# A change to a kernel

A Trainium2 kernel in Tile for eight cores. Each change is traced through the code before it is run; then its result is given, and at the end why.

## The inputs

From the reference program:

~~~python
D_MODEL = 1024
BATCH = 1
SEQ = 1024
DEPTH = 2
N_A = DEPTH // 2
N_B = DEPTH - N_A
HEAD_DIM = 64
MIX_WIDTH = D_MODEL
MEM_LEN = 256
MEM_HEADS = 4
MEM_WIDTH = MEM_HEADS * HEAD_DIM
MAIN_WIDTH = MIX_WIDTH - MEM_WIDTH
POOL_WINDOWS = (2, 4, 8, 16)
POOL_GROUPS = len(POOL_WINDOWS)
POOL_GROUP_DIM = MAIN_WIDTH // POOL_GROUPS
SWA_Q_HEADS = MAIN_WIDTH // HEAD_DIM
SWA_KV_HEADS = 4
SWA_GROUP = SWA_Q_HEADS // SWA_KV_HEADS
KV_WIDTH = 2 * SWA_KV_HEADS * HEAD_DIM
MEM_KV_WIDTH = 2 * MEM_WIDTH
WINDOW = 128
BLOCK = 128
D_FF = 4 * D_MODEL
EPS = 1e-6
kernel_name = "yoco_pool_swa_sink_hybrid"
_drawn_inputs = setup_float32
def setup_float32(seed: int = 0) -> dict:
    key = jax.random.key(0)
    ks = jax.random.split(key, 20)
    f32 = jnp.float32
    def nrm(k, shape, scale):
        return jax.random.normal(k, shape, f32) * scale
    def gain(k, shape):
        return 1.0 + 0.02 * jax.random.normal(k, shape, f32)
    return {
        "x": nrm(ks[0], (BATCH, SEQ, D_MODEL), 1.0),
        "mem": nrm(ks[1], (BATCH, MEM_LEN, D_MODEL), 1.0),
        "norm_mix": gain(ks[2], (DEPTH, D_MODEL)),
        "w_in": nrm(ks[3], (DEPTH, D_MODEL, MIX_WIDTH), D_MODEL ** -0.5),
        "pool_w": nrm(ks[4], (N_A, POOL_GROUPS, POOL_GROUP_DIM, POOL_GROUP_DIM), POOL_GROUP_DIM ** -0.5),
        "pool_scale": gain(ks[5], (N_A, MAIN_WIDTH)),
        "kv_norm": gain(ks[6], (D_MODEL,)),
        "w_kv": nrm(ks[7], (D_MODEL, KV_WIDTH), D_MODEL ** -0.5),
        "k_norm": gain(ks[8], (HEAD_DIM,)),
        "q_norm": gain(ks[9], (N_B, HEAD_DIM)),
        "sinks": nrm(ks[10], (N_B, SWA_Q_HEADS), 0.5),
        "mem_norm": gain(ks[11], (DEPTH, D_MODEL)),
        "w_mem_kv": nrm(ks[12], (DEPTH, D_MODEL, MEM_KV_WIDTH), D_MODEL ** -0.5),
        "mem_q_norm": gain(ks[13], (DEPTH, HEAD_DIM)),
        "mem_k_norm": gain(ks[14], (DEPTH, HEAD_DIM)),
        "w_out": nrm(ks[15], (DEPTH, MIX_WIDTH, D_MODEL), MIX_WIDTH ** -0.5),
        "norm_mlp": gain(ks[16], (DEPTH, D_MODEL)),
        "w_up": nrm(ks[17], (DEPTH, D_MODEL, D_FF), D_MODEL ** -0.5),
        "w_down": nrm(ks[18], (DEPTH, D_FF, D_MODEL), D_FF ** -0.5),
    }
def setup_float32(seed=0):
    import zlib
    import numpy as np
    out = dict(_drawn_inputs(seed))
    spreads = {}
    factors = {'norm_mix': 3.985,
     'pool_scale': 4.198,
     'kv_norm': 8.0,
     'k_norm': 8.0,
     'q_norm': 8.0,
     'sinks': 200.0,
     'mem_norm': 8.0,
     'mem_q_norm': 8.0,
     'mem_k_norm': 8.0,
     'norm_mlp': 2.696}
    for name, (base, spread) in spreads.items():
        noise = np.random.default_rng([zlib.crc32(name.encode()), seed]).standard_normal(out[name].shape)
        drawn = base * np.exp(spread * noise) if base else spread * noise
        out[name] = __import__('jax').numpy.asarray(drawn.astype(out[name].dtype))
    for name, factor in factors.items():
        out[name] = (out[name] * factor).astype(out[name].dtype)
    return out
def setup_inputs():
    return {k: jnp.asarray(v).astype(jnp.bfloat16) for k, v in setup_float32(0).items()}
~~~

## The kernel

This version passes the check below. Parts that the changes do not touch are left out, as marked.

~~~python
from contextlib import ExitStack
from concourse import bass, mybir
from concourse.libnrt import PhysicalAddress
from concourse.replica_groups import get_dma_mask_from_physical, logical_to_physical_core_id
F32 = mybir.dt.float32
F16 = mybir.dt.float16
BF = mybir.dt.bfloat16
ACT = mybir.ActivationFunctionType
OP = mybir.AluOpType
AX = mybir.AxisListType
EPS = 1e-6
NEG = -1.0e30
def input_shard_spec():
    return {
        "w_up": (None, None, "hbm"),
        "w_down": (None, "hbm", None),
        "pool_w": (None, "hbm", None, None),
        "pool_scale": (None, "hbm"),
        "sinks": (None, "hbm"),
    }
def kernel(tc, ins, outs):
    with ExitStack() as es:
        _body(tc, ins, outs, es)
def _body(tc, ins, outs, es):
    nc = tc.nc
    pe, dve, act, gp, sp = nc.tensor, nc.vector, nc.scalar, nc.gpsimd, nc.sync
    out = outs[0]
    cst = es.enter_context(tc.sbuf_pool(name="cst", bufs=1))
    wts = es.enter_context(tc.sbuf_pool(name="wts", bufs=1))
    per = es.enter_context(tc.sbuf_pool(name="per", bufs=1))
    wk = es.enter_context(tc.sbuf_pool(name="wk", bufs=2))
    ps = es.enter_context(tc.psum_pool(name="ps", bufs=2))
    def mm_ps(name):
        return ps.tile([128, 512], F32, name=name, tag="mm", bufs=6)
    def at_ps(name):
        return ps.tile([128, 512], F32, name=name, tag="mm", bufs=6)
    def tr_ps(name):
        return ps.tile([128, 8, 128], F16, name=name, tag="tr", bufs=2)
# ... lines 39 to 41 left out
    recvs = {(k, b, n): per.tile([128, 512], F16, name=f"rc_{k}{b}{n}") for k in "od" for b in (1, 0) for n in (0, 1)}
    kvp = [per.tile([128, 512], F16, name=f"kvp{i}") for i in range(3)]
    gat = [per.tile([128, 3, 1024], BF, name=f"gat{b}") for b in range(2)]
    NX = 21
    slot = [0]
    wi = [wts.tile([128, 8, 384], BF, name="wi0", tag="wi"), None]
    wq = [wts.tile([128, 8, 128], BF, name="wq0", tag="wq"), None]
    wmk = [wts.tile([128, 8, 2, 128], BF, name="wmk0", tag="wmk0"), wts.tile([128, 8, 2, 128], BF, name="wmk1")]
    wo = [wts.tile([128, 4, 1024], BF, name="wo0", tag="wo"), None]
    wb = wts.tile([128, 4, 384], BF, name="wb")
    grow = cst.tile([32, 128], BF, name="grow")
    grow2 = cst.tile([70, 128], BF, name="grow2")
    G_MIX, G_MEM = (0, 8), (16, 24)
    G_MLP, G_KV, G_PS, G_MQ, G_MK, G_Q, G_K = (32, 40), 48, 56, 96, 98, 100, 101
    act.dma_start(out=grow[0:16, :], in_=ins["norm_mix"][:, :].rearrange("l (c p) -> (l c) p", p=128))
    act.dma_start(out=grow[16:32, :], in_=ins["mem_norm"][:, :].rearrange("l (c p) -> (l c) p", p=128))
    xs = [per.tile([128, 1024], BF, name=f"x{b}", tag=f"xk{b}") for b in range(2)]
    xh = per.tile([16, 1024], BF, name="xh", tag="fin0")
    mem_sb = [per.tile([128, 1024], BF, name=f"mem{c}", tag=f"z{c}") for c in range(2)]
    x = ins["x"]
    for c in range(2):
        act.dma_start(out=mem_sb[c][:], in_=ins["mem"][0, 128 * c:128 * c + 128, :])
    for b in (1, 0):
        sp.dma_start(out=xs[b][:], in_=x[0, bass.ds(g_ * 256 + 128 * b, 128), :])
    sp.dma_start(out=xh[:], in_=x[0, bass.ds((g_ * 256 + 1008) % 1024, 16), :])
    ids = cst.tile([128, 8], F32, name="ids")
    gp.iota(ids[:], [[1, 8]], base=0, channel_multiplier=0, allow_small_or_imprecise_dtypes=True)
    par = cst.tile([128, 4, 2], F32, name="par")
    gp.iota(par[:], [[0, 4], [1, 2]], base=0, channel_multiplier=0, allow_small_or_imprecise_dtypes=True)
    idc = cst.tile([128, 2], F32, name="idc")
    eps = cst.tile([128, 1], F32, name="eps")
    gp.memset(eps[:], EPS)
    ident = cst.tile([128, 128], F16, name="ident")
    gp.memset(ident[:], 1.0)
    gp.affine_select(out=ident[:], in_=ident[:], pattern=[[-1, 128]], compare_op=OP.is_equal, fill=0.0,
                     base=0, channel_multiplier=1)
    identb = cst.tile([128, 128], BF, name="identb")
    gp.tensor_copy(out=identb[:], in_=ident[:])
    gp.tensor_copy(out=idc[:, 0:1], in_=ids[:, bass.ds(pid, 1)])
    gp.tensor_copy(out=idc[:, 1:2], in_=par[:].rearrange("p a b -> p (a b)")[:, bass.ds(pid, 1)])
    iot = cst.tile([128, 128], F32, name="iot")
    gp.iota(iot[:], [[1, 128]], base=0, channel_multiplier=-1, allow_small_or_imprecise_dtypes=True)
    tok1 = cst.tile([128, 16], F32, name="tok1")
    gp.iota(tok1[:], [[1, 16]], base=1, channel_multiplier=0, allow_small_or_imprecise_dtypes=True)
    gp.memset(grow2[0:64, :], 0.0)
    gp.memset(wb[:], 0.0)
    act.preload_act_table_set("natural_log_exp_and_others")
    inflight = []
    ahead = [8]
    def load(out_, in_):
        depth = ahead[0]
        d = sp.dma_start(out=out_, in_=in_)
        inflight.append(d)
        if len(inflight) > depth:
            tc.add_manual_dep(d.ins, inflight[-1 - depth].ins.name,
                              mybir.DependencyInfo(mybir.DependencyClass.Sync, mybir.DependencyReason.DATA),
                              reason="bounded queue ahead of the exchanges")
    def load_wi(l):
        v = ins["w_in"][l].rearrange("(c p) n -> p c n", p=128)
        if l == 0:
            load(wi[l][:], v[:, :, bass.ds(t_ * 384, 384)])
        else:
            wi[1] = wts.tile([128, 8, 384], BF, name="wi1", tag="wi")
            wq[1] = wts.tile([128, 8, 128], BF, name="wq1", tag="wq")
            for i in range(3):
                for a in range(2):
                    load(wi[1][:, :, 128 * i + 64 * a:128 * i + 64 * a + 64], v[:, :, bass.ds(t_ * 384 + 192 * a + 64 * i, 64)])
        load(wq[l][:], v[:, :, bass.ds(t_ * 128 + 768, 128)])
    def load_pair_cols(dst, src):
        v = src.rearrange("(c p) n -> p c n", p=128)
        for a in range(2):
            load(dst[:, :, a, :], v[:, :, bass.ds(t_ * 128 + 256 * a, 128)])
    def load_wo(l):
        v = ins["w_out"][l]
        if l == 1:
            wo[1] = wts.tile([128, 4, 1024], BF, name="wo1", tag="wo")
        if l == 0:
            load(wo[l][:, 0:3, :], v[bass.ds(t_ * 384, 384), :].rearrange("(c p) n -> p c n", p=128))
        else:
            for a in range(2):
                load(wo[l][64 * a:64 * a + 64, 0:3, :], v[bass.ds(t_ * 384 + 192 * a, 192), :].rearrange("(c p) n -> p c n", p=64))
        load(wo[l][:, 3, :], v[bass.ds(t_ * 128 + 768, 128), :])
    wu = [[None] * 8, [None] * 8]
    wd = [[None] * 8, [None] * 8]
    def load_up(l):
        v = ins["w_up"][l].rearrange("(c p) n -> p c n", p=128)
        for i in range(8):
            wu[l][i] = wts.tile([128, 8, 256], BF, name=f"wu{l}_{i}", tag=f"wu{i}")
            load(wu[l][i][:], v[:, :, 256 * i:256 * i + 256])
    def load_down(l):
        v = ins["w_down"][l].rearrange("(i c p) n -> i p c n", p=128, c=2)
        for i in range(8):
            wd[l][i] = wts.tile([128, 2, 1024], BF, name=f"wd{l}_{i}", tag=f"wd{i}")
            load(wd[l][i][:], v[i])
    load_wi(0)
    load_pair_cols(wmk[0], ins["w_mem_kv"][0])
    pw = ins["pool_w"][0]
    load(wb[:, 0, 0:192], pw[0, 0:128, :])
    load(wb[0:64, 1, 0:192], pw[0, 128:192, :])
    load(wb[64:128, 2, 192:384], pw[1, 0:64, :])
    load(wb[:, 3, 192:384], pw[1, 64:192, :])
    load_wo(0)
    ahead[0] = 3
    load_up(0)
    load_down(0)
    load_pair_cols(wmk[1], ins["w_mem_kv"][1])
    coll = []
    def xchg(dst, src, step, exp_ns=1500):
        i = slot[0]
        slot[0] += 1
        for arm in tc.SwitchCoreId([mybir.EngineType.Pool], n=128):
            L = arm.logical
# ... lines 154 to 162 left out
    def gather(b, n, src):
        i = slot[0]
        slot[0] += 1
        for arm in tc.SwitchCoreId([mybir.EngineType.Pool], n=128):
            L = arm.logical
# ... lines 168 to 174 left out
            if r == 0:
                tot = sum(get_dma_mask_from_physical(logical_to_physical_core_id(base + q), tgt).bit_count()
                          for q in range(2 + n, 8, 2))
                coll[0].wait_inc(coll[0].sems[i], tot, acquire=[gat[b][:, :, 512 * n:512 * n + 512]], expected_ns=2000)
    gc1 = cst.tile([128, 32], F32, name="gc1")
    gc2 = cst.tile([128, 70], F32, name="gc2")
    kg = cst.tile([128, 3], F32, name="kg")
    def gain_tables():
        dve.tensor_copy(out=grow2[64:70, 64:128], in_=grow2[64:70, 0:64])
        gt2_ps = ps.tile([128, 128], BF, name="gt2_ps", tag="tr", bufs=2)
        pe.transpose(gt2_ps[:, 0:70], grow2[:], identb[0:70, 0:70])
        dve.tensor_copy(out=gc2[:], in_=gt2_ps[:, 0:70])
        dve.scalar_tensor_tensor(out=kg[:, 0:2], in0=gcol(G_MQ, 2), scalar=0.125, in1=gcol(G_MK, 2),
                                 op0=OP.mult, op1=OP.mult)
        dve.scalar_tensor_tensor(out=kg[:, 2:3], in0=gcol(G_Q, 1), scalar=0.125, in1=gcol(G_K, 1),
                                 op0=OP.mult, op1=OP.mult)
    def gcol(base, cnt):
        return gc1[:, base:base + cnt] if base < 32 else gc2[:, base - 32:base - 32 + cnt]
    def gb(base, n=128, cnt=8):
        return gcol(base, cnt).unsqueeze(2).to_broadcast([128, cnt, n])
    def small(name, n=1):
        return wk.tile([128, n], F32, name=name, tag=name, bufs=4)
    uid = [0]
    def keep(n=1):
        uid[0] += 1
        return cst.tile([128, n], F32, name=f"k{uid[0]}")
    class Stats:
        def __init__(self, n=128):
            self.n, self.ss, self.t = n, keep(2), {}
        def half(self, src, i):
            n = self.n
            junk = wk.tile([128, 512], BF, name="junk", tag="junk", bufs=1)
            act.activation(out=junk[0:n, :], in_=src[:, 512 * i:512 * i + 512], func=ACT.Square, scale=1.0 / 32,
                           accum_out=self.ss[0:n, i:i + 1])
        def close(self):
            n = self.n
            ms, ln = self.t["ms"], self.t["ln"] = keep(), keep()
            dve.tensor_tensor(out=ms[0:n, :], in0=self.ss[0:n, 0:1], in1=self.ss[0:n, 1:2], op=OP.add)
            act.activation(out=ln[0:n, :], in_=ms[0:n, :], func=ACT.Ln, bias=eps[0:n, :])
        def need(self, *keys):
            n, ln = self.n, self.t["ln"]
            for key in keys:
                t = self.t[key] = keep()
                if key == "rs":
                    act.activation(out=t[0:n, :], in_=ln[0:n, :], func=ACT.Exp, scale=-0.5)
                elif key == "rs2":
                    act.activation(out=t[0:n, :], in_=ln[0:n, :], func=ACT.Exp, scale=-1.0)
                elif key == "nhl":
                    dve.tensor_scalar(out=t[0:n, :], in0=ln[0:n, :], scalar1=-0.5, scalar2=None, op0=OP.mult)
                elif key == "dg":
                    et = small("et")
                    dve.tensor_scalar(out=et[:], in0=self.t["ms"][:], scalar1=EPS, scalar2=EPS, op0=OP.add, op1=OP.mult)
                    t = self.t[key] = wk.tile([128, 128], BF, name="dg", tag="dg", bufs=3)
                    dve.tensor_scalar(out=t[:], in0=ident[:], scalar1=et[:], scalar2=None, op0=OP.mult)
        def __getitem__(self, key):
            return self.t[key][0:self.n, :]
    class Transposer:
        def __init__(self, src, n, idn):
            self.src, self.n, self.idn, self.tp = src, n, idn, [None, None]
        def pe(self, hf):
            n = self.n
            tp = self.tp[hf] = ps.tile([128, 4, 128], self.src.dtype, name="tp", tag="tr", bufs=2)
            for c in range(4):
                k = 4 * hf + c
                pe.transpose(tp[:, c, 0:n], self.src[0:n, 128 * k:128 * k + 128], self.idn[0:n, 0:n])
        def evac(self, hf, dst, g0):
            dve.tensor_tensor(out=dst[:, 4 * hf:4 * hf + 4, :], in0=self.tp[hf][:, :, 0:self.n],
                              in1=gb(g0 + 4 * hf, self.n, 4), op=OP.mult)
    def proj_T(dst_ps, wfn, xT, tsl):
        for c in range(8):
            pe.matmul(dst_ps, wfn(c), xT[:, c, tsl], start=(c == 0), stop=(c == 7))
    class KeyNorm:
        def __init__(self, kps, sts, col, dst):
            self.kps, self.sts, self.col, self.dst, self.n = kps, sts, col, dst, 128 * len(sts)
        def square(self):
            self.sq = wk.tile([128, 256], BF, name="ksq", tag="ksq")
            act.activation(out=self.sq[:, 0:self.n], in_=self.kps, func=ACT.Square)
        def mean(self):
            self.mp = mm_ps("ms_ps")
            for i, st in enumerate(self.sts):
                sl = slice(128 * i, 128 * i + 128)
                pe.matmul(self.mp[:, sl], bdo[:], self.sq[:, sl], start=True, stop=False)
                pe.matmul(self.mp[:, sl], onesb[:], st.t["dg"][:], start=False, stop=True)
        def rsqrt(self):
            n = self.n
            self.rk = wk.tile([128, 256], F32, name="rk", tag="rk")
            act.activation(out=self.rk[:, 0:n], in_=self.mp[:, 0:n], func=ACT.Ln)
            act.activation(out=self.rk[:, 0:n], in_=self.rk[:, 0:n], func=ACT.Exp, scale=-0.5)
        def apply(self):
            for a in range(2):
                pr = slice(64 * a, 64 * a + 64)
                dve.scalar_tensor_tensor(out=self.dst[pr, a, :], in0=self.kps[pr], scalar=kg[pr, self.col:self.col + 1],
                                         in1=self.rk[pr, 0:self.n], op0=OP.mult, op1=OP.mult)
    def halves(ap):
        return ap.rearrange("p (x y) -> p x y", y=64)[:, ::3, :]
    class Queries:
        def __init__(self, nt, st):
            self.nt, self.st, self.qps = nt, st, mm_ps("q_ps")
        def proj(self, i, wfn, xT):
            proj_T(self.qps[:, 128 * i:128 * i + 128], wfn, xT, slice(0, 128))
        def evac(self):
            n = 128 * self.nt
            self.qT = wk.tile([128, 512], F16, name="qT", tag="qT", bufs=3)
            act.copy(out=self.qT[:, 0:n], in_=self.qps[:, 0:n])
            self.sq = wk.tile([128, 512], BF, name="qsq", tag="qsq")
            dve.tensor_tensor(out=self.sq[:, 0:n], in0=self.qps[:, 0:n], in1=self.qT[:, 0:n], op=OP.mult)
        def mean(self):
            self.sp = mm_ps("st_ps")
            for i in range(self.nt):
                pe.matmul(self.sp[:, 2 * i:2 * i + 2], self.sq[:, 128 * i:128 * i + 128], hones[:], start=True, stop=True)
        def rsqrt(self):
            n = 2 * self.nt
            self.rq = keep(8)
            act.activation(out=self.rq[:, 0:n], in_=self.sp[:, 0:n], func=ACT.Ln, scale=self.st["rs2"], bias=eps[:])
            act.activation(out=self.rq[:, 0:n], in_=self.rq[:, 0:n], func=ACT.Exp, scale=-0.5, bias=self.st["nhl"])
    class Unit:
        def finish_p(self):
            dve.reciprocal(out=self.sm[:], in_=self.sm[:])
            for a in range(2):
                dve.tensor_scalar(out=self.e[:, a, 0:256], in0=self.e[:, a, 0:256], scalar1=self.sm[:, a:a + 1],
                                  scalar2=None, op0=OP.mult)
        def turn(self):
            self.tp = ps.tile([128, 4, 128], F16, name="ptp", tag="tr", bufs=2)
            for a in range(2):
                for c in range(2):
                    pe.transpose(self.tp[:, 2 * a + c, :], self.e[:, a, 128 * c:128 * c + 128], ident[:])
        def turn_evac(self):
            self.pT = wk.tile([128, 4, 128], F16, name="pT", tag="pT", bufs=3)
            act.copy(out=self.pT[:], in_=self.tp[:])
        def pv(self):
            self.o = mm_ps("o_ps")
            for k in range(4):
                a, c = k // 2, k % 2
                pe.matmul(self.o[:, 0:128], self.values(c, a), self.pT[:, k, :], start=(k == 0), stop=(k == 3))
        def out(self):
            dve.tensor_copy(out=self.dst, in_=self.o[:, 0:128])
    class MemUnit(Unit):
        def __init__(self, l, q, tile_, dst):
            self.l, self.q, self.t, self.dst = l, q, tile_, dst
        def values(self, c, a):
            return mvp[self.l][:, c, 128 * a:128 * a + 128]
        def scores(self):
            self.s = mm_ps("s_ps")
            pe.matmul(self.s[:], self.q.qT[:, 128 * self.t:128 * self.t + 128],
                      mkp[self.l][:].rearrange("p a m -> p (a m)"), start=True, stop=True)
        def logits(self):
            self.s3 = self.s[:].rearrange("p (a m) -> p a m", a=2)
            mx = small("mmx", 2)
            dve.tensor_reduce(out=mx[:], in_=self.s3, axis=AX.X, op=OP.max)
            self.nb = small("mnb", 2)
            dve.scalar_tensor_tensor(out=self.nb[:], in0=mx[:], scalar=-1.0, in1=self.q.rq[:, 2 * self.t:2 * self.t + 2],
                                     op0=OP.mult, op1=OP.mult)
        def exps(self):
            self.e = wk.tile([128, 2, 260], F16, name="se", tag="se", bufs=3)
            self.sm = small("ssm", 2)
            for a in range(2):
                h_ = 2 * self.t + a
                act.activation(out=self.e[:, a, 0:256], in_=self.s3[:, a, :], func=ACT.Exp, scale=self.q.rq[:, h_:h_ + 1],
                               bias=self.nb[:, a:a + 1], accum_out=self.sm[:, a:a + 1])
    sbt = [per.tile([128, 2, 260], F32, name=f"sbt{i}") for i in range(3)]
    class SwaUnit(Unit):
        def __init__(self, b, i, q, dst):
            self.b, self.i, self.q, self.dst = b, i, q, dst
        def values(self, c, a):
            return kvp[self.b + c][:, 256 + 128 * a:384 + 128 * a]
        def scores(self):
            self.s = mm_ps("s_ps")
            for k in (1, 0) if self.b == 1 else (0, 1):
                pe.matmul(self.s[:, 256 * k:256 * k + 256], self.q.qT[:, 128 * self.i:128 * self.i + 128],
                          kvp[self.b + k][:, 0:256], start=True, stop=True)
        def logits(self):
            s4 = self.s[:].rearrange("p (k a m) -> p a k m", k=2, a=2)
            sb = sbt[self.i]
            for a in range(2):
                h_ = 2 * self.i + a
                dve.scalar_tensor_tensor(out=sb[:, a, 0:256].rearrange("p (k m) -> p k m", k=2), in0=s4[:, a],
                                         scalar=self.q.rq[:, h_:h_ + 1], in1=bias[:, h_], op0=OP.mult, op1=OP.add)
            self.ng = small("sng", 2)
            dve.tensor_reduce(out=self.ng[:], in_=sb[:, :, 0:257], axis=AX.X, op=OP.max, negate=True)
        def exps(self):
            sb = sbt[self.i]
            self.e = wk.tile([128, 2, 260], F16, name="se", tag="se", bufs=3)
            self.sm = small("ssm", 2)
            for a in range(2):
                act.activation(out=self.e[:, a, 0:257], in_=sb[:, a, 0:257], func=ACT.Exp, bias=self.ng[:, a:a + 1],
                               accum_out=self.sm[:, a:a + 1])
    h = [per.tile([128, 1024], F32, name=f"h{b}") for b in range(2)]
    h16 = [per.tile([128, 1024], F16, name=f"hh{b}") for b in range(2)]
    zT = [per.tile([128, 16, 128], BF, name=f"zT{b}", tag=f"z{b}") for b in range(2)]
    xT_ = [per.tile([128, 8, 128], F16, name=f"xTa{b}") for b in range(2)]
    xK_ = [per.tile([128, 8, 128], F16, name=f"xTk{b}", tag=f"xk{b}") for b in range(2)]
    aT_ = [per.tile([128, 4, 128], F16, name=f"aT{b}") for b in range(2)]
    HS = (slice(0, 512), slice(512, 1024))
    def partial_steps(b, nk, lfn, rfn, key, base, exp_ns, scale=None, per_step=2):
        part = wk.tile([128, 1024], F16, name="part", tag="part")
# ... lines 370 to 384 left out
    def sum16(b, key, n):
        dve.tensor_tensor(out=h16[b][:, HS[n]], in0=h[b][:, HS[n]], in1=recvs[key, b, n][:], op=OP.add)
    def sum32(b, key, n):
        gp.tensor_tensor(out=h[b][:, HS[n]], in0=h[b][:, HS[n]], in1=recvs[key, b, n][:], op=OP.add)
    def out_steps(l, b, base, per_step=2):
        return partial_steps(b, 4, lambda k: aT_[b][:, k, :], lambda k, n: wo[l][:, k, 512 * n:512 * n + 512], "o", base,
                             (3000, 1500)[l], per_step=per_step)
    mst = {}
    def mlp_in_steps(l, b):
        st, tr = Stats(), Transposer(h16[b], 128, ident)
        def second():
            sum16(b, "o", 1)
            tr.pe(1)
            tr.evac(1, xT_[b], G_MLP[l])
            st.half(h16[b], 1)
        def last():
            for n in range(2):
                sum32(b, "o", n)
            st.close()
            st.need("rs2")
            mst[b] = st
        def first():
            sum16(b, "o", 0)
            tr.pe(0)
            tr.evac(0, xT_[b], G_MLP[l])
            st.half(h16[b], 0)
        return [first, second, last]
    def up_steps(l, b):
        z = [None]
        def step(i, m):
            if m == 0:
                z[0] = mm_ps("z_ps")
            for c in range(8):
                pe.matmul(z[0][:, 128 * m:128 * m + 128], wu[l][2 * i + m // 2][:, c, 128 * (m % 2):128 * (m % 2) + 128],
                          xT_[b][:, c, :], start=(c == 0), stop=(c == 7))
            if m == 3:
                zr = wk.tile([128, 512], F32, name="zr", tag="zr")
                act.activation(out=zr[:], in_=z[0][:], func=ACT.Relu)
                dve.tensor_tensor(out=zT[b][:, 4 * i:4 * i + 4, :].rearrange("p m t -> p (m t)"),
                                  in0=zr[:], in1=z[0][:], op=OP.mult)
        return [lambda i=i, m=m: step(i, m) for i in range(4) for m in range(4)]
    def down_steps(l, b):
        return partial_steps(b, 16, lambda k: zT[b][:, k, :],
                             lambda k, n: wd[l][k // 2][:, k % 2, 512 * n:512 * n + 512], "d", h[b], (2500, 1500)[l],
                             scale=lambda: mst[b]["rs2"])
    def run(steps):
        for f in steps:
            f()
    def weave(main, *fills):
        left = [list(f) for _, _, f in fills]
        for i, f in enumerate(main):
            f()
            for (at, every, _), q in zip(fills, left):
                if q and i >= at and (i - at) % every == 0:
                    q.pop(0)()
        for q in left:
            run(q)
    hones = cst.tile([128, 2], BF, name="hones")
# ... lines 443 to 445 left out
    bdo = cst.tile([128, 128], BF, name="bdo")
# ... lines 447 to 449 left out
    onesb = cst.tile([128, 128], BF, name="onesb")
    gp.memset(onesb[:], 1.0)
    mkp = [per.tile([128, 2, 256], F16, name=f"mkp{l}") for l in range(2)]
    mvp = [per.tile([128, 2, 256], F16, name=f"mvp{l}") for l in range(2)]
    for z in (mkp[0], mvp[0]):
        gp.memset(z[:], 0.0)
    memT = [per.tile([128, 8, 256], F16, name=f"memT{l}", tag=f"mT{l}") for l in range(2)]
    mem_st = [Stats(), Stats()]
    xst = [Stats(), Stats()]
    sth = Stats(16)
    xhT = per.tile([128, 8, 16], F16, name="xhT")
    u = [per.tile([128, 384], F16, name=f"u{b}") for b in range(2)]
    uh = per.tile([16, 384], F16, name="uh")
    q0 = {}
    bias = cst.tile([128, 6, 2, 128], F32, name="bias")
    def mem_T(l, c):
        tr = Transposer(mem_sb[c], 128, identb)
        for hf in range(2):
            tr.pe(hf)
            tr.evac(hf, memT[l][:, :, 128 * c:128 * c + 128], G_MEM[l])
    def mem_kv_steps(l):
        kn = [None]
        def k():
            kp = mm_ps("mk_ps")
            proj_T(kp[:, 0:256], lambda c: wmk[l][:, c, 0, :], memT[l], slice(0, 256))
            kn[0] = KeyNorm(kp[:, 0:256], mem_st, l, mkp[l])
            kn[0].square()
        def v(mc):
            vp = mm_ps("mv_ps")
            for c in range(8):
                pe.matmul(vp[:, 0:128], memT[l][:, c, 128 * mc:128 * mc + 128], wmk[l][:, c, 1, :],
                          start=(c == 0), stop=(c == 7))
            act.activation(out=halves(mvp[l][:, mc, :]), in_=vp[:, 0:128].rearrange("p (a y) -> p a y", a=2),
                           func=ACT.Copy, scale=mem_st[mc]["rs"])
        def r():
            kn[0].mean()
            kn[0].rsqrt()
        return [k, lambda: v(0), r, lambda: v(1), lambda: kn[0].apply()]
    def x_T(src, n, st, dst):
        tr = Transposer(src, n, identb)
        for hf in range(2):
            tr.pe(hf)
            tr.evac(hf, dst, G_MIX[0])
            st.half(src, hf)
    def in_proj0(dst, xT, n, st):
        up = mm_ps("u_ps")
        for c in range(8):
            pe.matmul(up[0:n, 0:384], xT[:, c, :], wi[0][:, c, :], start=(c == 0), stop=(c == 7))
        act.activation(out=dst[:], in_=up[0:n, 0:384], func=ACT.Copy, scale=st["rs"])
    dT_, mx_ = {}, {}
    def pool_d(b):
        d = mm_ps("d_ps")
        own = (pow0, pow1)[b]
        spec = ((0, 0, 0, 1), (128, 1, 0, 2), (384, 2, 1, 1))
        for col, ck, j0, nj in spec:
            dst = d[:, col:col + 128 * nj]
            pe.matmul(dst, u[b][:, 128 * ck:128 * ck + 128],
                      own[:, j0:j0 + nj, :].rearrange("p j t -> p (j t)"), start=True, stop=False)
            if b == 1:
                pe.matmul(dst, u[0][:, 128 * ck:128 * ck + 128],
                          ppr1[:, j0:j0 + nj, :].rearrange("p j t -> p (j t)"), start=False, stop=True)
            else:
                pe.matmul(dst, uh[:, 128 * ck:128 * ck + 128],
                          ppr0[:, j0:j0 + nj, :].rearrange("p j t -> p (j t)"), start=False, stop=True)
        dT_[b] = wk.tile([128, 4, 128], F16, name="dT", tag="dT")
        act.copy(out=dT_[b][:].rearrange("p s t -> p (s t)"), in_=d[:])
    def pool_mx(b):
        mx, dT = mm_ps("mx_ps"), dT_[b]
        for oc, ks in enumerate(((0, 1), (0, 1, 2, 3), (2, 3))):
            for i, k in enumerate(ks):
                pe.matmul(mx[:, 128 * oc:128 * oc + 128], wb[:, k, 128 * oc:128 * oc + 128], dT[:, k, :],
                          start=(i == 0), stop=(i == len(ks) - 1))
        dve.tensor_tensor(out=aT_[b][:, 0:3, :], in0=mx[:, 0:384].rearrange("p (c t) -> p c t", c=3),
                          in1=gb(G_PS, 128, 3), op=OP.mult)
    def build_bias():
        btmp = wk.tile([128, 512], F32, name="btmp", tag="zr")
        dist = btmp[:, 0:256].rearrange("p (k m) -> p k m", k=2)
        gp.iota(dist, [[-128, 2], [-1, 128]], base=128, channel_multiplier=1, allow_small_or_imprecise_dtypes=True)
        mask = btmp[:, 256:512].rearrange("p (k m) -> p k m", k=2)
        m2 = bias[:, 0]
        dve.tensor_scalar(out=mask, in0=dist, scalar1=0.0, scalar2=NEG, op0=OP.is_lt, op1=OP.mult)
        dve.tensor_scalar(out=m2, in0=dist, scalar1=128.0, scalar2=NEG, op0=OP.is_ge, op1=OP.mult)
        dve.tensor_tensor(out=mask, in0=mask, in1=m2, op=OP.add)
        dve.tensor_scalar(out=dist, in0=dist, scalar1=sfac[:], scalar2=None, op0=OP.mult)
        for i in range(3):
            for a in range(2):
                sl = 2.0 ** (-8.0 * (i + 3 * a + 1) / 12.0)
                h = 2 * i + a
                dve.scalar_tensor_tensor(out=bias[:, h], in0=dist, scalar=sl, in1=mask, op0=OP.mult, op1=OP.add)
    for z in gat:
        gp.memset(z[:], 0.0)
    gp.dma_start(out=grow2[64:66, 0:64], in_=ins["mem_q_norm"][:, :])
    gp.dma_start(out=grow2[66:68, 0:64], in_=ins["mem_k_norm"][:, :])
    gp.dma_start(out=grow2[68:69, 0:64], in_=ins["q_norm"][:, :])
    gp.dma_start(out=grow2[69:70, 0:64], in_=ins["k_norm"][:].rearrange("(a c) -> a c", a=1))
    gp.dma_start(out=grow2[24:27, :], in_=ins["pool_scale"][0].rearrange("(c p) -> c p", p=128))
    gp.dma_start(out=grow2[0:16, :], in_=ins["norm_mlp"][:, :].rearrange("l (c p) -> (l c) p", p=128))
    gp.dma_start(out=grow2[16:24, :], in_=ins["kv_norm"][:].rearrange("(c p) -> c p", p=128))
    sink_raw = cst.tile([128, 6], BF, name="sink_raw")
    gp.dma_start(out=sink_raw[:], in_=ins["sinks"][0:1, :].to_broadcast([128, 6]))
    idf = cst.tile([128, 1], F32, name="idf")
    tf = cst.tile([128, 1], F32, name="tf")
    ng0 = cst.tile([128, 1], F32, name="ng0")
    fm = cst.tile([128, 1], F32, name="fm")
    sfac = cst.tile([128, 1], F32, name="sfac")
    wj = cst.tile([128, 2], F32, name="wj")
    wm = cst.tile([128, 4], F32, name="wm")
    rwj = cst.tile([128, 2], F32, name="rwj")
    rz = cst.tile([128, 2], F32, name="rz")
    tmp2 = cst.tile([128, 48], F32, name="tmp2")
    band_t = wk.tile([128, 384], F32, name="band_t", tag="zr")
    dio, ge0 = iot[:], band_t[:, 0:128]
    bands = (band_t[:, 128:256], band_t[:, 256:384])
    cnt = tmp2[:, 0:32].rearrange("p (j t) -> p j t", j=2)
    pow1 = cst.tile([128, 2, 128], F16, name="pow1")
    pow0 = cst.tile([128, 2, 128], F16, name="pow0")
    ppr1 = cst.tile([128, 2, 128], F16, name="ppr1")
    ppr0 = cst.tile([16, 2, 128], F16, name="ppr0")
    def core_consts():
        dve.tensor_copy(out=idf[:], in_=idc[:, 0:1])
        dve.tensor_copy(out=tf[:], in_=idc[:, 1:2])
        dve.tensor_scalar(out=ng0[:], in0=idf[:], scalar1=2.0, scalar2=None, op0=OP.is_ge)
        dve.tensor_scalar(out=fm[:], in0=ng0[:], scalar1=-NEG, scalar2=NEG, op0=OP.mult, op1=OP.add)
        dve.tensor_scalar(out=sfac[:], in0=tf[:], scalar1=15.0 / 16, scalar2=-1.0, op0=OP.mult, op1=OP.add)
        for j in range(2):
            dve.tensor_scalar(out=wj[:, j:j + 1], in0=tf[:], scalar1=6.0 * (j + 1), scalar2=2.0 * (j + 1),
                              op0=OP.mult, op1=OP.add)
        dve.tensor_scalar(out=wm[:, 0:2], in0=wj[:], scalar1=-128.0, scalar2=None, op0=OP.add)
        dve.tensor_scalar(out=wm[:, 2:4], in0=wj[:], scalar1=-16.0, scalar2=None, op0=OP.add)
        dve.reciprocal(out=rwj[:], in_=wj[:])
        dve.tensor_scalar(out=rz[:], in0=rwj[:], scalar1=ng0[:], scalar2=None, op0=OP.mult)
    def band_consts():
        dve.tensor_scalar(out=ge0, in0=dio, scalar1=0.0, scalar2=None, op0=OP.is_ge)
        for j in range(2):
            w1, band = wj[:, j:j + 1], bands[j]
            dve.scalar_tensor_tensor(out=band, in0=dio, scalar=w1, in1=ge0, op0=OP.is_lt, op1=OP.mult)
            dve.scalar_tensor_tensor(out=pow1[:, j, :], in0=band, scalar=rwj[:, j:j + 1], in1=ident[:],
                                     op0=OP.mult, op1=OP.subtract)
            dve.tensor_scalar(out=ppr1[:, j, :], in0=dio, scalar1=wm[:, j:j + 1], scalar2=rwj[:, j:j + 1],
                              op0=OP.is_lt, op1=OP.mult)
            dve.tensor_scalar(out=ppr0[:, j, :], in0=dio[0:16], scalar1=wm[0:16, 2 + j:3 + j],
                              scalar2=rz[0:16, j:j + 1], op0=OP.is_lt, op1=OP.mult)
            dve.tensor_scalar(out=cnt[:, j], in0=tok1[:], scalar1=w1, scalar2=w1, op0=OP.min, op1=OP.subtract)
            dve.scalar_tensor_tensor(out=cnt[:, j], in0=cnt[:, j], scalar=ng0[:], in1=cnt[:, j],
                                     op0=OP.mult, op1=OP.subtract)
            dve.tensor_scalar(out=cnt[:, j], in0=cnt[:, j], scalar1=-1.0, scalar2=w1, op0=OP.mult, op1=OP.add)
            dve.tensor_copy(out=pow0[:, j, 16:128], in_=pow1[:, j, 16:128])
        dve.reciprocal(out=cnt, in_=cnt)
        for j in range(2):
            dve.tensor_tensor(out=cnt[:, j], in0=cnt[:, j], in1=bands[j][:, 0:16], op=OP.mult)
            dve.tensor_tensor(out=pow0[:, j, 0:16], in0=cnt[:, j], in1=ident[:, 0:16], op=OP.subtract)
    coll.append(es.enter_context(tc.collective(
        replica_groups=[list(range(8))], shared_outs=[*[r[:] for r in recvs.values()], kvp[0][:], *[q[:] for q in gat]],
        sems=NX)))
    es.enter_context(tc.manual_schedule(engines={mybir.EngineType.PE, mybir.EngineType.DVE, mybir.EngineType.Activation}))
    gt_ps = ps.tile([128, 128], BF, name="gt_ps", tag="tr", bufs=2)
    pe.transpose(gt_ps[:, 0:32], grow[:], identb[0:32, 0:32])
    core_consts()
    dve.tensor_copy(out=gc1[:], in_=gt_ps[:, 0:32])
    for b in (1, 0):
        x_T(xs[b], 128, xst[b], xT_[b])
        xst[b].close()
        xst[b].need("rs", "rs2", "nhl")
        if b == 1:
            band_consts()
    x_T(xh, 16, sth, xhT)
    sth.close()
    sth.need("rs")
    for c in range(2):
        mem_T(0, c)
        mem_st[c].half(mem_sb[c], 0)
        mem_st[c].half(mem_sb[c], 1)
        mem_st[c].close()
        mem_st[c].need("rs", "dg")
        in_proj0(u[1 - c], xT_[1 - c], 128, xst[1 - c])
    in_proj0(uh, xhT, 16, sth)
    gain_tables()
    for b in (1, 0):
        q0[b] = Queries(1, xst[b])
        q0[b].proj(0, lambda c: wq[0][:, c, :], xT_[b])
        q0[b].evac()
    pool_d(1)
    mk = mem_kv_steps(0)
    mk[0]()
    for b in (1, 0):
        q0[b].mean()
        q0[b].rsqrt()
    mk[2]()
    mk[4]()
    pool_d(0)
    m0 = {b: MemUnit(0, q0[b], 0, aT_[b][:, 3, :]) for b in (1, 0)}
    m0[1].scores()
    m0[0].scores()
    m0[1].logits()
    m0[1].exps()
    pool_mx(1)
    mk[1]()
    m0[0].logits()
    m0[0].exps()
    mk[3]()
    pool_mx(0)
    op = {b: out_steps(0, b, xs[b], 3) for b in (1, 0)}
    m0[1].finish_p()
    m0[1].turn()
    m0[1].turn_evac()
    op[1][0]()
    op[1][2]()
    m0[0].finish_p()
    m0[0].turn()
    m0[0].turn_evac()
    m0[1].pv()
    m0[1].out()
    op[0][0]()
    op[0][2]()
    op[1][1]()
    op[1][3]()
    m0[0].pv()
    m0[0].out()
    op[0][1]()
    op[0][3]()
    for c in range(2):
        mem_T(1, c)
    run(mlp_in_steps(0, 1))
    weave(up_steps(0, 1), (5, 2, mlp_in_steps(0, 0)))
    def late_consts():
        for z in (mkp[1], mvp[1], kvp[1], kvp[2]):
            dve.memset(z[:], 0.0)
        for i in range(3):
            dve.tensor_copy(out=sbt[i][:, :, 256], in_=sink_raw[:].rearrange("p (a i) -> p i a", a=2)[:, i])
    weave(up_steps(0, 0), (1, 2, [late_consts, *mem_kv_steps(1), build_bias]))
    wkv = wts.tile([128, 8, 2, 128], BF, name="wkv", tag="wmk0")
    load_pair_cols(wkv, ins["w_kv"])
    load_wi(1)
    load_wo(1)
    load_up(1)
    run(down_steps(0, 1))
    st1, q1 = [Stats(), Stats()], {}
    def front_steps(b):
        st, tr = st1[b], Transposer(h16[b], 128, ident)
        s = {}
        dst = kvp[b + 1]
        def first():
            sum16(b, "d", 0)
            tr.pe(0)
            tr.evac(0, xK_[b], G_KV)
            tr.evac(0, xT_[b], G_MIX[1])
            st.half(h16[b], 0)
# ... lines 697 to 719 left out
        def apply():
            s["kn"].apply()
            if b == 1:
                xchg(kvp[0][:], dst[:], lambda r: (r + 2) % 8, 3000)
        def q(i):
            if i == 0:
                q1[b] = Queries(4, st)
            j = (3, 0, 1, 2)[i]
            q1[b].proj(j, (lambda c: wi[1][:, c, 128 * j:128 * j + 128]) if j < 3 else (lambda c: wq[1][:, c, :]), xT_[b])
        def qe():
            q1[b].evac()
        def qm():
            q1[b].mean()
            q1[b].rsqrt()
# ... lines 734 to 786 left out
    fin = [per.tile([128, 1024], BF, name=f"fin{b}", tag=f"mT{b}") for b in range(2)]
    def final(b, n):
        dve.tensor_tensor(out=fin[b][:, HS[n]], in0=h[b][:, HS[n]], in1=recvs["d", b, n][:], op=OP.add)
        gather(b, n, fin[b])
    def store(b):
        sp.dma_start(out=out[0, 128 * b:128 * b + 128, :], in_=fin[b][:])
        sp.dma_start(out=out[0, 256:1024, :].rearrange("(g b p) d -> b p g d", b=2, p=128)[b], in_=gat[b][:])
# ... lines 794 to 801 left out
~~~

## The check

Each version is built for the chip and then run in the instruction-level simulator with its race detector on. The run must end, and the outputs must be finite and agree with the reference within bounds. A version can fail by a data race, a semaphore race, a deadlock, NaN or inf, wrong values, a read of memory that it has not written, or a refusal by the build. The simulator fills memory that was never written with NaN and refuses most reads of bytes that still belong to an earlier tile. Tile gives a tile its slot at its first write; tiles of one tag take their slots in the order in which the code first writes them, while other ready work may be reordered; a deadlock over slots is found when the kernel is built.

## Change 1, to the kernel above

~~~diff
--- before.py
+++ after.py
@@ -84,10 +84,19 @@
     tok1 = cst.tile([128, 16], F32, name="tok1")
     gp.iota(tok1[:], [[1, 16]], base=1, channel_multiplier=0, allow_small_or_imprecise_dtypes=True)
     gp.memset(grow2[0:64, :], 0.0)
+    gp.dma_start(out=grow2[64:66, 0:64], in_=ins["mem_q_norm"][:, :])
+    gp.dma_start(out=grow2[66:68, 0:64], in_=ins["mem_k_norm"][:, :])
+    gp.dma_start(out=grow2[68:69, 0:64], in_=ins["q_norm"][:, :])
+    gp.dma_start(out=grow2[69:70, 0:64], in_=ins["k_norm"][:].rearrange("(a c) -> a c", a=1))
+    gp.dma_start(out=grow2[24:27, :], in_=ins["pool_scale"][0].rearrange("(c p) -> c p", p=128))
+    gp.dma_start(out=grow2[0:16, :], in_=ins["norm_mlp"][:, :].rearrange("l (c p) -> (l c) p", p=128))
+    gp.dma_start(out=grow2[16:24, :], in_=ins["kv_norm"][:].rearrange("(c p) -> c p", p=128))
+    sink_raw = cst.tile([128, 6], BF, name="sink_raw")
+    gp.dma_start(out=sink_raw[:], in_=ins["sinks"][0:1, :].to_broadcast([128, 6]))
     gp.memset(wb[:], 0.0)
     act.preload_act_table_set("natural_log_exp_and_others")
     inflight = []
-    ahead = [8]
+    ahead = [4]
     def load(out_, in_):
         depth = ahead[0]
         d = sp.dma_start(out=out_, in_=in_)
@@ -133,8 +142,8 @@
         for i in range(8):
             wd[l][i] = wts.tile([128, 2, 1024], BF, name=f"wd{l}_{i}", tag=f"wd{i}")
             load(wd[l][i][:], v[i])
+    load_pair_cols(wmk[0], ins["w_mem_kv"][0])
     load_wi(0)
-    load_pair_cols(wmk[0], ins["w_mem_kv"][0])
     pw = ins["pool_w"][0]
     load(wb[:, 0, 0:192], pw[0, 0:128, :])
     load(wb[0:64, 1, 0:192], pw[0, 128:192, :])
@@ -206,10 +215,17 @@
             junk = wk.tile([128, 512], BF, name="junk", tag="junk", bufs=1)
             act.activation(out=junk[0:n, :], in_=src[:, 512 * i:512 * i + 512], func=ACT.Square, scale=1.0 / 32,
                            accum_out=self.ss[0:n, i:i + 1])
-        def close(self):
+        def full(self, src):
+            n = self.n
+            junk = wk.tile([128, 1024], BF, name="junkf", tag="part", bufs=2)
+            act.activation(out=junk[0:n, :], in_=src[:], func=ACT.Square, scale=1.0 / 32, accum_out=self.ss[0:n, 0:1])
+        def close(self, whole=False):
             n = self.n
             ms, ln = self.t["ms"], self.t["ln"] = keep(), keep()
-            dve.tensor_tensor(out=ms[0:n, :], in0=self.ss[0:n, 0:1], in1=self.ss[0:n, 1:2], op=OP.add)
+            if whole:
+                self.t["ms"] = ms = self.ss[:, 0:1]
+            else:
+                dve.tensor_tensor(out=ms[0:n, :], in0=self.ss[0:n, 0:1], in1=self.ss[0:n, 1:2], op=OP.add)
             act.activation(out=ln[0:n, :], in_=ms[0:n, :], func=ACT.Ln, bias=eps[0:n, :])
         def need(self, *keys):
             n, ln = self.n, self.t["ln"]
@@ -490,7 +506,6 @@
         for hf in range(2):
             tr.pe(hf)
             tr.evac(hf, dst, G_MIX[0])
-            st.half(src, hf)
     def in_proj0(dst, xT, n, st):
         up = mm_ps("u_ps")
         for c in range(8):
@@ -536,17 +551,6 @@
                 sl = 2.0 ** (-8.0 * (i + 3 * a + 1) / 12.0)
                 h = 2 * i + a
                 dve.scalar_tensor_tensor(out=bias[:, h], in0=dist, scalar=sl, in1=mask, op0=OP.mult, op1=OP.add)
-    for z in gat:
-        gp.memset(z[:], 0.0)
-    gp.dma_start(out=grow2[64:66, 0:64], in_=ins["mem_q_norm"][:, :])
-    gp.dma_start(out=grow2[66:68, 0:64], in_=ins["mem_k_norm"][:, :])
-    gp.dma_start(out=grow2[68:69, 0:64], in_=ins["q_norm"][:, :])
-    gp.dma_start(out=grow2[69:70, 0:64], in_=ins["k_norm"][:].rearrange("(a c) -> a c", a=1))
-    gp.dma_start(out=grow2[24:27, :], in_=ins["pool_scale"][0].rearrange("(c p) -> c p", p=128))
-    gp.dma_start(out=grow2[0:16, :], in_=ins["norm_mlp"][:, :].rearrange("l (c p) -> (l c) p", p=128))
-    gp.dma_start(out=grow2[16:24, :], in_=ins["kv_norm"][:].rearrange("(c p) -> c p", p=128))
-    sink_raw = cst.tile([128, 6], BF, name="sink_raw")
-    gp.dma_start(out=sink_raw[:], in_=ins["sinks"][0:1, :].to_broadcast([128, 6]))
     idf = cst.tile([128, 1], F32, name="idf")
     tf = cst.tile([128, 1], F32, name="tf")
     ng0 = cst.tile([128, 1], F32, name="ng0")
@@ -557,120 +561,118 @@
     rwj = cst.tile([128, 2], F32, name="rwj")
     rz = cst.tile([128, 2], F32, name="rz")
     tmp2 = cst.tile([128, 48], F32, name="tmp2")
-    band_t = wk.tile([128, 384], F32, name="band_t", tag="zr")
-    dio, ge0 = iot[:], band_t[:, 0:128]
-    bands = (band_t[:, 128:256], band_t[:, 256:384])
+    band_t = wk.tile([128, 256], F32, name="band_t", tag="zr")
+    dio = iot[:]
+    iot2 = wk.tile([128, 128], F32, name="iot2", tag="zr")
+    bands = (band_t[:, 0:128], band_t[:, 128:256])
+    fz = cst.tile([128, 1], F32, name="fz")
     cnt = tmp2[:, 0:32].rearrange("p (j t) -> p j t", j=2)
     pow1 = cst.tile([128, 2, 128], F16, name="pow1")
     pow0 = cst.tile([128, 2, 128], F16, name="pow0")
     ppr1 = cst.tile([128, 2, 128], F16, name="ppr1")
     ppr0 = cst.tile([16, 2, 128], F16, name="ppr0")
-    def core_consts():
-        dve.tensor_copy(out=idf[:], in_=idc[:, 0:1])
-        dve.tensor_copy(out=tf[:], in_=idc[:, 1:2])
-        dve.tensor_scalar(out=ng0[:], in0=idf[:], scalar1=2.0, scalar2=None, op0=OP.is_ge)
-        dve.tensor_scalar(out=fm[:], in0=ng0[:], scalar1=-NEG, scalar2=NEG, op0=OP.mult, op1=OP.add)
-        dve.tensor_scalar(out=sfac[:], in0=tf[:], scalar1=15.0 / 16, scalar2=-1.0, op0=OP.mult, op1=OP.add)
+    dve.tensor_copy(out=idf[:], in_=idc[:, 0:1])
+    dve.tensor_copy(out=tf[:], in_=idc[:, 1:2])
+    dve.tensor_scalar(out=ng0[:], in0=idf[:], scalar1=2.0, scalar2=None, op0=OP.is_ge)
+    dve.tensor_scalar(out=fz[:], in0=ng0[:], scalar1=-1.0, scalar2=1.0, op0=OP.mult, op1=OP.add)
+    dve.tensor_scalar(out=fm[:], in0=ng0[:], scalar1=-NEG, scalar2=NEG, op0=OP.mult, op1=OP.add)
+    dve.tensor_scalar(out=sfac[:], in0=tf[:], scalar1=15.0 / 16, scalar2=-1.0, op0=OP.mult, op1=OP.add)
+    for j in range(2):
+        dve.tensor_scalar(out=wj[:, j:j + 1], in0=tf[:], scalar1=6.0 * (j + 1), scalar2=2.0 * (j + 1),
+                          op0=OP.mult, op1=OP.add)
+    dve.tensor_scalar(out=wm[:, 0:2], in0=wj[:], scalar1=-128.0, scalar2=None, op0=OP.add)
+    dve.tensor_scalar(out=wm[:, 2:4], in0=wj[:], scalar1=-16.0, scalar2=None, op0=OP.add)
+    dve.reciprocal(out=rwj[:], in_=wj[:])
+    dve.tensor_scalar(out=rz[:], in0=rwj[:], scalar1=ng0[:], scalar2=None, op0=OP.mult)
+    ge0 = iot2
+    gp.tensor_scalar(out=ge0[:], in0=dio, scalar1=0.0, scalar2=None, op0=OP.is_ge)
+    for j in range(2):
+        w1 = wj[:, j:j + 1]
+        gp.tensor_scalar(out=ppr1[:, j, :], in0=dio, scalar1=wm[:, j:j + 1], scalar2=rwj[:, j:j + 1],
+                         op0=OP.is_lt, op1=OP.mult)
+        gp.tensor_scalar(out=ppr0[:, j, :], in0=dio[0:16], scalar1=wm[0:16, 2 + j:3 + j],
+                         scalar2=rz[0:16, j:j + 1], op0=OP.is_lt, op1=OP.mult)
+        gp.tensor_scalar(out=cnt[:, j], in0=tok1[:], scalar1=w1, scalar2=w1, op0=OP.min, op1=OP.subtract)
+        gp.tensor_scalar(out=cnt[:, j], in0=cnt[:, j], scalar1=fz[:], scalar2=w1, op0=OP.mult, op1=OP.add)
+    def band_consts():
         for j in range(2):
-            dve.tensor_scalar(out=wj[:, j:j + 1], in0=tf[:], scalar1=6.0 * (j + 1), scalar2=2.0 * (j + 1),
-                              op0=OP.mult, op1=OP.add)
-        dve.tensor_scalar(out=wm[:, 0:2], in0=wj[:], scalar1=-128.0, scalar2=None, op0=OP.add)
-        dve.tensor_scalar(out=wm[:, 2:4], in0=wj[:], scalar1=-16.0, scalar2=None, op0=OP.add)
-        dve.reciprocal(out=rwj[:], in_=wj[:])
-        dve.tensor_scalar(out=rz[:], in0=rwj[:], scalar1=ng0[:], scalar2=None, op0=OP.mult)
-    def band_consts():
-        dve.tensor_scalar(out=ge0, in0=dio, scalar1=0.0, scalar2=None, op0=OP.is_ge)
-        for j in range(2):
-            w1, band = wj[:, j:j + 1], bands[j]
-            dve.scalar_tensor_tensor(out=band, in0=dio, scalar=w1, in1=ge0, op0=OP.is_lt, op1=OP.mult)
-            dve.scalar_tensor_tensor(out=pow1[:, j, :], in0=band, scalar=rwj[:, j:j + 1], in1=ident[:],
+            dve.scalar_tensor_tensor(out=bands[j], in0=dio, scalar=wj[:, j:j + 1], in1=ge0[:], op0=OP.is_lt, op1=OP.mult)
+            dve.scalar_tensor_tensor(out=pow1[:, j, :], in0=bands[j], scalar=rwj[:, j:j + 1], in1=ident[:],
                                      op0=OP.mult, op1=OP.subtract)
-            dve.tensor_scalar(out=ppr1[:, j, :], in0=dio, scalar1=wm[:, j:j + 1], scalar2=rwj[:, j:j + 1],
-                              op0=OP.is_lt, op1=OP.mult)
-            dve.tensor_scalar(out=ppr0[:, j, :], in0=dio[0:16], scalar1=wm[0:16, 2 + j:3 + j],
-                              scalar2=rz[0:16, j:j + 1], op0=OP.is_lt, op1=OP.mult)
-            dve.tensor_scalar(out=cnt[:, j], in0=tok1[:], scalar1=w1, scalar2=w1, op0=OP.min, op1=OP.subtract)
-            dve.scalar_tensor_tensor(out=cnt[:, j], in0=cnt[:, j], scalar=ng0[:], in1=cnt[:, j],
-                                     op0=OP.mult, op1=OP.subtract)
-            dve.tensor_scalar(out=cnt[:, j], in0=cnt[:, j], scalar1=-1.0, scalar2=w1, op0=OP.mult, op1=OP.add)
-            dve.tensor_copy(out=pow0[:, j, 16:128], in_=pow1[:, j, 16:128])
+    def band_edge():
         dve.reciprocal(out=cnt, in_=cnt)
+        dve.tensor_copy(out=pow0[:, :, 16:128], in_=pow1[:, :, 16:128])
         for j in range(2):
             dve.tensor_tensor(out=cnt[:, j], in0=cnt[:, j], in1=bands[j][:, 0:16], op=OP.mult)
             dve.tensor_tensor(out=pow0[:, j, 0:16], in0=cnt[:, j], in1=ident[:, 0:16], op=OP.subtract)
+    for z in gat:
+        gp.memset(z[:], 0.0)
     coll.append(es.enter_context(tc.collective(
         replica_groups=[list(range(8))], shared_outs=[*[r[:] for r in recvs.values()], kvp[0][:], *[q[:] for q in gat]],
         sems=NX)))
     es.enter_context(tc.manual_schedule(engines={mybir.EngineType.PE, mybir.EngineType.DVE, mybir.EngineType.Activation}))
     gt_ps = ps.tile([128, 128], BF, name="gt_ps", tag="tr", bufs=2)
     pe.transpose(gt_ps[:, 0:32], grow[:], identb[0:32, 0:32])
-    core_consts()
     dve.tensor_copy(out=gc1[:], in_=gt_ps[:, 0:32])
-    for b in (1, 0):
-        x_T(xs[b], 128, xst[b], xT_[b])
-        xst[b].close()
-        xst[b].need("rs", "rs2", "nhl")
-        if b == 1:
-            band_consts()
-    x_T(xh, 16, sth, xhT)
-    sth.close()
-    sth.need("rs")
     for c in range(2):
         mem_T(0, c)
-        mem_st[c].half(mem_sb[c], 0)
-        mem_st[c].half(mem_sb[c], 1)
-        mem_st[c].close()
+        x_T(xs[1 - c], 128, xst[1 - c], xT_[1 - c])
+    for c in range(2):
+        mem_st[c].full(mem_sb[c])
+        mem_st[c].close(True)
         mem_st[c].need("rs", "dg")
-        in_proj0(u[1 - c], xT_[1 - c], 128, xst[1 - c])
-    in_proj0(uh, xhT, 16, sth)
+        xst[1 - c].full(xs[1 - c])
+        xst[1 - c].close(True)
+        xst[1 - c].need("rs", "rs2", "nhl")
+    x_T(xh, 16, sth, xhT)
+    sth.full(xh)
+    sth.close(True)
+    sth.need("rs")
     gain_tables()
+    mk = mem_kv_steps(0)
+    mk[0]()
+    mk[1]()
+    mk[2]()
+    mk[3]()
+    band_consts()
+    mk[4]()
+    in_proj0(u[1], xT_[1], 128, xst[1])
+    in_proj0(u[0], xT_[0], 128, xst[0])
     for b in (1, 0):
         q0[b] = Queries(1, xst[b])
         q0[b].proj(0, lambda c: wq[0][:, c, :], xT_[b])
         q0[b].evac()
-    pool_d(1)
-    mk = mem_kv_steps(0)
-    mk[0]()
+    m0 = {b: MemUnit(0, q0[b], 0, aT_[b][:, 3, :]) for b in (1, 0)}
+    in_proj0(uh, xhT, 16, sth)
     for b in (1, 0):
         q0[b].mean()
         q0[b].rsqrt()
-    mk[2]()
-    mk[4]()
-    pool_d(0)
-    m0 = {b: MemUnit(0, q0[b], 0, aT_[b][:, 3, :]) for b in (1, 0)}
+    band_edge()
     m0[1].scores()
     m0[0].scores()
     m0[1].logits()
     m0[1].exps()
-    pool_mx(1)
-    mk[1]()
+    pool_d(1)
     m0[0].logits()
+    pool_d(0)
     m0[0].exps()
-    mk[3]()
-    pool_mx(0)
-    op = {b: out_steps(0, b, xs[b], 3) for b in (1, 0)}
     m0[1].finish_p()
     m0[1].turn()
     m0[1].turn_evac()
-    op[1][0]()
-    op[1][2]()
+    pool_mx(1)
     m0[0].finish_p()
+    m0[1].pv()
+    m0[1].out()
     m0[0].turn()
     m0[0].turn_evac()
-    m0[1].pv()
-    m0[1].out()
-    op[0][0]()
-    op[0][2]()
-    op[1][1]()
-    op[1][3]()
+    pool_mx(0)
+    op = {b: out_steps(0, b, xs[b], 4) for b in (1, 0)}
+    run(op[1])
     m0[0].pv()
     m0[0].out()
-    op[0][1]()
-    op[0][3]()
-    for c in range(2):
-        mem_T(1, c)
+    run(op[0])
     run(mlp_in_steps(0, 1))
-    weave(up_steps(0, 1), (5, 2, mlp_in_steps(0, 0)))
+    weave(up_steps(0, 1), (3, 2, mlp_in_steps(0, 0)), (9, 2, [lambda c=c: mem_T(1, c) for c in range(2)]))
     def late_consts():
         for z in (mkp[1], mvp[1], kvp[1], kvp[2]):
             dve.memset(z[:], 0.0)
~~~

### Trace

1. The diff, in order.
- `grow2` and `sink_raw` DMAs on `gp` move up, right after `gp.memset(grow2[0:64, :], 0.0)`; `ahead` goes from 8 to 4.
- `load_pair_cols(wmk[0], ...)` now precedes `load_wi(0)`.
- `Stats.full` is new: scratch `junkf` [128,1024] BF under tag "part"; `close(True)` uses `ss[:, 0:1]` as `ms`.
- `x_T` drops `st.half`.
- `band_t` shrinks to [128,256]; `iot2` joins tag "zr"; `fz` is new in `cst`.
- Core constants leave their function and run before the collective; `ge0`, `ppr1`, `ppr0` and `cnt` move to `gp`; `band_edge` is split off; the `gat` memsets move down.
- The prologue of PE, DVE and Activation work is reordered (tags "tr", "mm", "part", "se").
- `mem_T(1, c)` moves from before `run(mlp_in_steps(0, 1))` into the weave with `up_steps(0, 1)`, at step 9 with stride 2; `mlp_in_steps(0, 0)` starts at 3 instead of 5.

2. Do the moved `grow2` DMAs race with the memset or with their reader? Rows 0:16, 16:24 and 24:27 follow the memset of 0:64 in code, and rows 64:70 columns 0:64 are filled by the DMAs. `gain_tables` fills columns 64:128 of those rows before `pe.transpose(gt2_ps[:, 0:70], grow2[:], ...)`. Every byte has a writer, and Tile records the overlapping accesses. Closed.

3. Does `full` leave something unwritten? `accum_out=self.ss[0:n, 0:1]` writes column 0, and `close(True)` reads only column 0. The scale 1/32 squared is 1/1024, so one sum over 1024 columns is the same mean as two halves added. The "dg" key reads `self.t["ms"][:]`, a [128,1] view written by `full` for n = 128. `junkf` takes 2048 bytes, the same as the F16 `part` tile. The spare `keep()` for `ms` is never written or read. For `xh`, n = 16 and `ln[0:16]` is written and read alike. Clean.

4. Are the band constants equal in value? Old: c = min(tok, w) - w, then c·ng0 - c, then times -1 plus w, which is c(1 - ng0) + w. New: c·fz + w with fz = 1 - ng0. For core 0 (ng0 = 0) both give min(tok, w); for core 2 both give w. All operands of the `gp.tensor_scalar` calls are SBUF; the skill's PSUM page bars GpSimd only from PSUM. The values agree.

5. Tag "zr" has 2 slots. First writes in code order: `iot2` (the `ge0` write), then `band_t` in `band_consts`, then `zr` at step 3 of `up_steps(0, 1)`. `iot2` is last read in `band_consts` and `band_t` in `band_edge`, both earlier in DVE order than that step. `pow0` is finished by `band_edge` before `pool_d(0)`; `pow1` and `ppr1` are ready for `pool_d(1)`. No jam here.

6. PSUM tag "mm", 6 slots, in the new order: `mk_ps` lives from `mk[0]` to `mk[4]`, with `mv_ps` and `ms_ps` released between; then `u_ps`, `q_ps` and `st_ps`, each evacuated soon; then two `s_ps`, two `d_ps`, `mx_ps`, `o_ps`. At `pool_d(0)` s1 is already consumed by `exps` and d1 by its `act.copy`, so live tiles are s0 and d0. Tag "tr" holds a tile only between a transpose and its copy. The printed part stays below six; the body of `partial_steps` is left out.

7. The moved `mem_T(1, c)`: what does it read, and who takes those bytes next? It reads `mem_sb[c]`, declared `per.tile([128, 1024], BF, name=f"mem{c}", tag=f"z{c}")`. The pool `per` has `bufs=1`. The other user is `zT = [per.tile([128, 16, 128], BF, name=f"zT{b}", tag=f"z{b}") ...]`. So `zT[1]` needs the single slot of tag "z1", held by `mem_sb[1]` until its last reader, the transposes of `mem_T(1, 1)`, is done.

8. When is `zT[1]` first written? `up_steps(0, 1)` has 16 steps in (i, m) order. Steps 0 to 2 only issue matmuls. Step 3 (i = 0, m = 3) does the `Relu` into `zr` and then, on DVE, `dve.tensor_tensor(out=zT[b][:, 4 * i:4 * i + 4, :]...`, for b = 1. That is the first write.

9. When does `mem_T(1, 1)` come? In `weave` the fill `(9, 2, [...])` pops c = 0 after step 9 and c = 1 after step 11. In the old code both ran before `up_steps(0, 1)`, so the slot was free at step 3. Now the first write of `zT[1]` precedes the last reads of `mem_sb[1]` in code order by eight steps.

10. Could PE run ahead to step 11 while DVE stands at step 3, and thereby free the slot? PE, DVE and Activation are under `manual_schedule`, so each keeps its code order. After step 3's `f()`, the fill `(3, 2, mlp_in_steps(0, 0))` pops `first`: `sum16(0, "o", 0)` on DVE writes `h16[0]`, then `tr.pe(0)` on PE transposes `h16[0]`. That DVE add stands behind the blocked `zT[1]` write. PE therefore stops at `tr.pe(0)`, before step 4, and never issues the transposes of `mem_T(1, 1)`.

11. The cycle: the DVE write of `zT[1]` waits for the release of `mem_sb[1]`; the release waits for PE transposes after step 11; PE waits at `tr.pe(0)` for `sum16`; `sum16` waits behind the `zT[1]` write in DVE order. Nothing outside these engines can release the slot, and `bufs=1` gives no second buffer for "z1".

12. Tag "z0" for comparison: `zT[0]` is first written in `up_steps(0, 0)`, after `mem_T(1, 0)` at step 9 of the earlier weave. Only b = 1 jams. The bodies of `xchg`, `gather` and `partial_steps` are left out and do not bear on this cycle.

13. Weighing: the constants, the statistics and the prologue reorder hold on the printed lines. The one fault is the moved `mem_T(1, 1)` against the first write of `zT[1]`. It depends on code order alone, so it holds on every schedule, and a slot cycle is found at the build before values or races could appear. The forecast is a deadlock.

Verdict before the run: it deadlocks (chance of passing: 3 in 100).

### Result

The version deadlocked.

~~~text
concourse.bass_interp.DeadlockException: Deadlock detected!
Tile zT1_234 (needed by I-1764, InstTensorTensor from kernel.py::439) is waiting for a slot of tag 'z1' of pool 'per' (bufs=1); all of that tag's slots are held by mem1_143.
Tile wu1_0_2143 (needed by I-2144, InstDMACopy from kernel.py::102) is waiting for a slot of tag 'wu0' of pool 'wts' (bufs=1); all of that tag's slots are held by wu0_0_189.
Tile wu1_1_2145 (needed by I-2146, InstDMACopy from kernel.py::102) is waiting for a slot of tag 'wu1' of pool 'wts' (bufs=1); all of that tag's slots are held by wu0_1_191.
Tile wu1_2_2147 (needed by I-2148, InstDMACopy from kernel.py::102) is waiting for a slot of tag 'wu2' of pool 'wts' (bufs=1); all of that tag's slots are held by wu0_2_193.
If the tiles on a line above must be live at the same time, raise bufs= for their tag or give some of them another tag.
Core 0, ins I-1765, InstTensorTensor from kernel.py::402 deadlocked waiting for instruction I-1764, InstTensorTensor from kernel.py::439 to start in instruction I-1765
Core 0, ins I-1767, InstMatmult from kernel.py::255 deadlocked waiting for instruction I-1765, InstTensorTensor from kernel.py::402 to complete in instruction I-1767
Core 0, ins I-1768, InstMatmult from kernel.py::255 deadlocked waiting for instruction I-1765, InstTensorTensor from kernel.py::402 to complete in instruction I-1768
Core 0, ins I-1768, InstMatmult from kernel.py::255 deadlocked waiting for instruction I-1767, InstMatmult from kernel.py::255 to start in instruction I-1768
Core 0, ins I-1769, InstMatmult from kernel.py::255 deadlocked waiting for instruction I-1767, InstMatmult from kernel.py::255 to start in instruction I-1769
Core 0, ins I-1770, InstMatmult from kernel.py::255 deadlocked waiting for instruction
~~~

## Trying a fix

Steps 7 to 11 of the trace found it: `zT1_234` needs tag `z1`, held by `mem1_143`; I-1765 is `sum16` and I-1767 and I-1768 are the transposes behind it. The repair must put `mem_T(1, 1)` before step 3; the `wu1` lines follow from this jam. The message is cut.

~~~diff
--- before.py
+++ after.py
@@ -673,5 +673,5 @@
     run(op[0])
     run(mlp_in_steps(0, 1))
-    weave(up_steps(0, 1), (3, 2, mlp_in_steps(0, 0)), (9, 2, [lambda c=c: mem_T(1, c) for c in range(2)]))
+    weave(up_steps(0, 1), (3, 2, mlp_in_steps(0, 0)), (1, 8, [lambda c=c: mem_T(1, c) for c in (1, 0)]))
     def late_consts():
         for z in (mkp[1], mvp[1], kvp[1], kvp[2]):
~~~

The fill now pops c = 1 after step 1, before the first write of `zT[1]` at step 3, and c = 0 after step 9, before `up_steps(0, 0)` writes `zT[0]`. Each transposed half takes one of two "tr" slots and is evacuated at once, and `memT[1]` is read only later. The remaining risk is a fault of the reordered prologue or of the left-out lines that the deadlock hid; the printed lines show none. Chance of passing: 88 in 100.

The patched version passed the check.

The run confirms that the build ends and the values hold with `mem_T(1, 1)` popped after step 1; the patched version was not run on a chip. It cures the fault and keeps both calls inside the weave, giving up only the later place of c = 1. "The repair must put `mem_T(1, 1)` before step 3" is too strong: a tag for `mem_sb` apart from `zT` would also end the cycle, if SBUF has room.

## Why change 1 failed

The message and the stated slot behaviour fit the rule: with `bufs=1`, a tile's first write waits until the last access of the tile that holds its tag's slot is done, here the last read of `mem_sb[1]`. Before the change, both `mem_T(1, c)` calls stood ahead of `run(mlp_in_steps(0, 1))`, so every read of `mem_sb` came before any write of `zT` in the held code order of PE and DVE.

On a chip. The build stops while the instructions are being ordered, so no program exists and nothing reaches a chip.

The trace in hindsight. The forecast was right, and by the real cause. Steps 7 to 11 decided it, and the message bears them out. Step 12 holds by the code order it quotes, and the patched version, which keeps `mem_T(1, 0)` after step 9, passes with it. The message alone could not show that, because DVE stopped before it reached the first write of `zT[0]`. Step 6 rested partly on the left-out body of `partial_steps`. The patched version keeps the new prologue, so on that run the constants, statistics, "zr" order and PSUM order of steps 2 to 6 stand.

To carry over. When a tile's last read is moved later, find the tile that takes over its slot of the tag; with `bufs=1` that is the next tile of the tag. If that tile's first write now comes before the read in code order, check that the read can still run while the write waits. It cannot if an engine held to its code order has the read behind that write, or behind work that waits, directly or through other engines, for that write.
